# A change to a kernel

A Trainium2 kernel in Tile. Each change is traced through the code before it is run; then its result is given, and at the end why.

## The inputs

From the reference program:

~~~python
D_MODEL = 1024
BATCH = 1
SEQ = 512
DEPTH = 1
EPS = 1e-6
GLA_HEADS = 4
GLA_HDK = 48
GLA_HDV = 96
GLA_DK = GLA_HEADS * GLA_HDK
GLA_DV = GLA_HEADS * GLA_HDV
GLA_LR = 16
GLA_TAU = 16.0
GLA_CHUNK = 64
SB_HEADS = 6
SB_HD = 64
SB_W = SB_HEADS * SB_HD
SB_BLOCK = 128
POOL_WINDOWS = (2, 4, 8, 16)
POOL_GROUPS = 4
POOL_GC = 64
POOL_W = POOL_GROUPS * POOL_GC
POOL_MAX = 16
D_MIX = GLA_DV + SB_W + POOL_W
PROJ_SIZES = (GLA_DK, GLA_DK, GLA_DV, GLA_DV, GLA_LR, SB_W, SB_W, SB_W, POOL_W)
D_PROJ = GLA_DK * 2 + GLA_DV * 2 + GLA_LR + SB_W * 3 + POOL_W
MOE_GROUPS = 4
MOE_EPG = 8
N_EXPERTS = MOE_GROUPS * MOE_EPG
MOE_TOPK = 2
D_EXPERT = 256
PLE_DIM = 256
kernel_name = "hybrid_gla_stickbreak_pool_hmoe"
_drawn_inputs = setup_inputs
def setup_inputs(seed: int = 0) -> dict:
    key = jax.random.key(seed)
    ks = jax.random.split(key, 24)
    L, D = DEPTH, D_MODEL
    nrm = lambda k, shape, s: jax.random.normal(k, shape, jnp.float32) * s
    gain = lambda k, shape: 1.0 + 0.02 * jax.random.normal(k, shape, jnp.float32)
    return {
        "x": nrm(ks[0], (BATCH, SEQ, D), 1.0),
        "p": nrm(ks[1], (DEPTH, BATCH, SEQ, PLE_DIM), 1.0),
        "norm1_g": gain(ks[2], (L, D)),
        "w_in": nrm(ks[3], (L, D, D_PROJ), D ** -0.5),
        "gla_w_lr2": nrm(ks[4], (L, GLA_LR, GLA_DK), GLA_LR ** -0.5),
        "gla_b_lr": nrm(ks[5], (L, GLA_DK), 0.1),
        "gla_norm_g": gain(ks[6], (L, GLA_HDV)),
        "pool_w": nrm(ks[7], (L, POOL_GROUPS, POOL_GC, POOL_GC), POOL_GC ** -0.5),
        "pool_scale": gain(ks[8], (L, POOL_W)),
        "w_out": nrm(ks[9], (L, D_MIX, D), D_MIX ** -0.5),
        "norm2_g": gain(ks[10], (L, D)),
        "router_group_w": nrm(ks[11], (L, D, MOE_GROUPS), D ** -0.5),
        "router_group_b": nrm(ks[12], (L, MOE_GROUPS), 0.01),
        "router_exp_w": nrm(ks[13], (L, D, N_EXPERTS), D ** -0.5),
        "router_exp_b": nrm(ks[14], (L, N_EXPERTS), 0.01),
        "exp_w_gate": nrm(ks[15], (L, N_EXPERTS, D, D_EXPERT), D ** -0.5),
        "exp_w_up": nrm(ks[16], (L, N_EXPERTS, D, D_EXPERT), D ** -0.5),
        "exp_w_down": nrm(ks[17], (L, N_EXPERTS, D_EXPERT, D), D_EXPERT ** -0.5),
        "ple_norm_g": gain(ks[18], (L, D)),
        "ple_gate_w": nrm(ks[19], (L, D, D), D ** -0.5),
        "ple_gate_b": nrm(ks[20], (L, D), 0.01),
        "ple_proj_w": nrm(ks[21], (L, PLE_DIM, D), PLE_DIM ** -0.5),
        "final_norm_g": gain(ks[22], (D,)),
    }
def setup_inputs(seed=0):
    import zlib
    import numpy as np
    out = dict(_drawn_inputs(seed))
    spreads = {}
    factors = {'gla_norm_g': 14.157,
     'pool_scale': 11.63,
     'router_group_b': 8.0,
     'router_exp_b': 18.707,
     'ple_norm_g': 64.0,
     'ple_gate_b': 64.0,
     'final_norm_g': 8.01,
     'norm2_g': 4.388}
    for name, (base, spread) in spreads.items():
        noise = np.random.default_rng([zlib.crc32(name.encode()), seed]).standard_normal(out[name].shape)
        drawn = base * np.exp(spread * noise) if base else spread * noise
        out[name] = __import__('jax').numpy.asarray(drawn.astype(out[name].dtype))
    for name, factor in factors.items():
        out[name] = (out[name] * factor).astype(out[name].dtype)
    return out
~~~

## The kernel

This version passes the check below. Parts that the changes do not touch are left out, as marked.

~~~python
from contextlib import ExitStack, nullcontext
import concourse.bass as bass
import concourse.tile as tile
from concourse import mybir
from concourse._compat import with_exitstack
F32 = mybir.dt.float32
F32R = mybir.dt.float32r
BF = mybir.dt.bfloat16
I32 = mybir.dt.int32
U32 = mybir.dt.uint32
U8 = mybir.dt.uint8
AF = mybir.ActivationFunctionType
ALU = mybir.AluOpType
PSUM = bass.MemoryType.PSUM
P = 128
S = 512
D = 1024
NT = S // P
KC = D // P
EPS = 1e-6
# ... lines 21 to 39 stand in the diff
        i = self.n[use] = self.n.get(use, -1) + 1
        banks = self.USES[use]
        return self.pool.tile([P, 512], F32, name=name, tag=f"b{banks[i % len(banks)]}")
def rsqrt_cols(nc, pool, ms, n, tag, K):
    r = pool.tile([P, n], F32, name=tag, tag=tag, bufs=2)
    nc.gpsimd.tensor_tensor(r, ms, K["mhalf"][:, :n], ALU.pow)
    return r
# ... lines 47 to 49 left out
def out_proj(nc, K, mixh, mixl, hf, t, ks):
    p = K["ps"]("po", "pj")
    n = 0
    ts_, hs = slice(t * P, (t + 1) * P), slice(hf * 512, hf * 512 + 512)
# ... lines 54 to 62 left out
def mixers(ctx, tc, A, K, dbg):
    nc = tc.nc
    V, SC, PE, G = nc.vector, nc.scalar, nc.tensor, nc.gpsimd
    ident, mix, ps = K["ident"], K["mix"], K["ps"]
    sv = mix.tile([P, NT, 512], F32, name="sv", tag="m0")[:, :, :384]
    chunk = {}
    for i, js in ((3, (2, 3)), (1, (4, 5)), (2, (6, 7))):
# ... lines 70 to 75 left out
    pp = pctx.enter_context(tc.tile_pool(name="proj", bufs=1, side="left"))
# ... lines 77 to 93 left out
    sb = sbctx.enter_context(tc.tile_pool(name="sb", bufs=1, side="right"))
# ... lines 95 to 101 left out
    def pj():
        return ps("pj", "pj")
# ... lines 104 to 130 left out
        SC.activation(xh[k], xr[k], AF.Copy, scale=g1[:, k:k + 1])
# ... lines 132 to 149 left out
    ms = pp.tile([P, NT], F32, name="ms")
# ... lines 151 to 156 left out
        for _ in range(n):
            PE.matmul(p, z[:, :P], z, start=True, stop=True)
    def rms_cols():
        pm = ps("pm", "po")
# ... lines 161 to 165 left out
        pr = ps("pr", "po")
# ... lines 167 to 169 left out
    def proj_T(j, blocks, at={}):
# ... lines 171 to 179 left out
        def rest():
            for (_, out, scale), q in zip(blocks, p):
                if isinstance(out, list):
                    for i, o in enumerate(out):
                        V.tensor_tensor(o, q[64 * i:64 * i + 64], R[64 * i:64 * i + 64], ALU.mult)
                elif scale is None:
                    V.tensor_tensor(out, q, R, ALU.mult)
                else:
                    V.scalar_tensor_tensor(out, q, scale, R, ALU.mult, ALU.mult)
        return rest
    def proj_tok(j, out, at={}, lr=None):
        p = [pz() if j == 1 else pj() for _ in range(3)] + [ps("po", "po") if j == 6 else pz()]
# ... lines 192 to 261 left out
        po = ps("po", "po")
# ... lines 263 to 287 left out
        SC.activation(y, p, AF.Copy, scale=pcol[:, 2 + c:3 + c])
# ... lines 289 to 291 left out
        SC.activation(tmp, tmp, AF.Exp, scale=-1.0)
        SC.activation(tmp, tmp, AF.Ln, bias=1.0)
# ... lines 294 to 306 left out
    def qk(j, *which, at={}):
        src = [half("sq")[:, :S] for _ in which]
        out = proj_T(j, [(i, x, 0.125 if kind == "q" else None) for x, (i, kind, c) in zip(src, which)], at)
        def rest():
            out()
            for x, (i, kind, c) in zip(src, which):
                if c not in sqk:
                    sqk[c] = K["eu"].tile([P, 4, S], F32R, name="sqk", tag=f"u{4 + c}")
                for e in range(2):
                    own, other = slice(64 * e, 64 * e + 64), slice(64 - 64 * e, 128 - 64 * e)
                    if kind == "q":
                        q = sqk[c][:, e]
                        SC.activation(q[own], x[own], AF.Copy)
                        V.tensor_tensor(q[other], x[own], q[own].bitcast(F32), ALU.subtract)
                    else:
                        k = sqk[c][:, 2 + e]
                        SC.activation(k[own], x[own], AF.Copy)
                        SC.activation(k[other], x[own], AF.Copy)
                        V.tensor_tensor(skl[own, c], x[own], k[own].bitcast(F32), ALU.subtract)
        return rest
    with tc.manual_schedule(engines={mybir.EngineType.PE}):
        warm(9)
        rest = qk(0, (0, "q", 0), (1, "k", 0), (2, "q", 1), at={7: rms_cols})
# ... lines 330 to 346 left out
        for i, src in enumerate((x[48:64, 0], x[112:, 0], x[48:64, 1])):
# ... lines 348 to 358 left out
    K["wo"] = {}
    for k in WO_EARLY:
        w = K["wo"][k] = K["eu"].tile([P, 2, D], F32R, name="wo", tag=f"u{k}")
        for hf in range(2):
            raw = pp.tile([P, 2, 400], F32, name="wraw", tag="wraw", bufs=3).rearrange("p k n -> p (k n)")[:, :512]
            hs = slice(hf * 512, hf * 512 + 512)
            nc.sync.dma_start(raw, A["w_out"][k][:, hs])
# ... lines 366 to 372 stand in the diff
    parts = (step for t in range(NT) for hf in range(2) for step in out_proj(nc, K, mixh, mixl, hf, t, WO_EARLY))
    def fill(n):
        for _ in range(n):
            next(parts, None)
    gctx = ExitStack()
    gl = gctx.enter_context(tc.tile_pool(name="gl", bufs=1, side="right"))
    E1 = gl.tile([P, 2, S], F32, name="E1")
# ... lines 380 to 395 left out
    pe.enter_context(tc.manual_schedule(engines={mybir.EngineType.PE}))
# ... lines 397 to 469 left out
    def finish(t):
        p = ps("pt", "z")
        for c in range(3):
            PE.transpose(p[:, c * P:(c + 1) * P], o[:, t, c * P:(c + 1) * P], ident)
        pv = p[:, :384].rearrange("p (c n) -> p c n", c=3)
        ts_ = slice(t * P, (t + 1) * P)
        SC.activation(m[:, :, 0, ts_], pv[:, :2], AF.Copy)
        SC.activation(mixh[2][:, ts_], pv[:, 2], AF.Copy)
        V.tensor_tensor(m[:, :, 1, ts_], pv[:, :2], m[:, :, 0, ts_].bitcast(F32), ALU.subtract)
        V.tensor_tensor(mixl[2][:, ts_], pv[:, 2], mixh[2][:, ts_].bitcast(F32), ALU.subtract)
# ... lines 480 to 496 left out
def body(tc, A, out, dbg=None, stage=9):
    nc = tc.nc
    G = nc.gpsimd
    with ExitStack() as ctx:
        K = {}
        per = ctx.enter_context(tc.tile_pool(name="per", bufs=1, side="left"))
        K["mix"] = ctx.enter_context(tc.tile_pool(name="mix", bufs=1, side="right"))
        K["ident"] = per.tile([P, P], F32, name="ident")
        K["mhalf"] = per.tile([P, 16], F32, name="mhalf")
        G.memset(K["mhalf"], -0.5)
        K["eu"] = ctx.enter_context(tc.tile_pool(name="eu", bufs=1, side="left"))
        K["ps"] = Banks(ctx.enter_context(tc.tile_pool(name="ps", bufs=1, space=PSUM)))
# ... lines 509 to 512 left out
def ffn(ctx, tc, A, K, mixh, mixl, out, dbg, stage):
    nc = tc.nc
    V, SC, PE, G = nc.vector, nc.scalar, nc.tensor, nc.gpsimd
    AX = mybir.AxisListType.X
    ident, mix = K["ident"], K["mix"]
    dram = ctx.enter_context(tc.tile_pool(name="dram", bufs=1, space=bass.MemoryType.DRAM))
    ul = ctx.enter_context(tc.tile_pool(name="ul", bufs=1, side="left"))
    cw = ctx.enter_context(tc.tile_pool(name="cw", bufs=1, side="left"))
    mw = ctx.enter_context(tc.tile_pool(name="mw", bufs=1, side="left"))
    ur = ctx.enter_context(tc.tile_pool(name="ur", bufs=1, side="right"))
    h1 = K["h1"]
    ring = [(ul, f"u{i}") for i in range(3, NL)] + [(K["eu"], f"u{k}") for k in WO_EARLY]
# ... lines 525 to 528 left out
    slot_of = {}
    def unit(dt, shape, slot=None):
        slot = slot or ring.pop(0)
        u = slot[0].tile(shape, dt, name="unit", tag=slot[1])
        slot_of[id(u)] = slot, u
        return u
    def free(*us):
        ring.extend(slot_of[id(u)][0] for u in us)
    def big(n, dt=F32, shape=(P, D)):
        return mw.tile(list(shape), dt, name="big", tag=f"big{n}")
    def xt_half(hf, dt=F32):
        return mw.tile([P, 4, P], dt, name="xT", tag=f"xT{hf}")
    order = ExitStack()
    order.enter_context(tc.manual_schedule(engines={mybir.EngineType.SP}))
    g2c = cw.tile([P, KC], F32, name="g2c")
# ... lines 544 to 554 stand in the diff
        raws = [unit(F32, [P, 2, D], slot) for slot in raw_slots]
        for i, k in enumerate(WO_LATE):
            raw = raws[i // 2][:, i % 2]
            nc.sync.dma_start(raw, A["w_out"][k])
            wo[k] = unit(F32R, [P, 2, D], wo_slots[i])
            SC.activation(wo[k][:, 0], raw, AF.Copy)
            (V if i >= 2 else G).tensor_tensor(wo[k][:, 1], raw, wo[k][:, 0].bitcast(F32), ALU.subtract)
    def part(hf, t, ks):
        for _ in out_proj(nc, K, mixh, mixl, hf, t, ks):
            pass
    slab, loads = {}, []
    def load_units(m=96):
        while ring and m and len(slab) < 96:
            n, m = len(slab), m - 1
            n = n - n % 6 + (0, 3, 1, 4, 2, 5)[n % 6]
            slab[n] = unit(F32, [P, 2048])
            loads.append(nc.sync.dma_start(slab[n], A["w_exp"][n // 3, n % 3]).ins)
            if len(loads) > AHEAD:
                tc.add_manual_dep(loads[-1], loads[-1 - AHEAD].name,
                                  mybir.DependencyInfo(mybir.DependencyClass.Sync, mybir.DependencyReason.DATA))
    load_wo()
    load_units(6)
    nc.sync.dma_start(g2c, A["norm2_c"])
    nc.sync.dma_start(rw, A["router_w"])
# ... lines 579 to 587 stand in the diff
    nc.sync.dma_start(pW, A["ple_proj_w"])
    eo = [mix.tile([P, 2, D], F32, name="eo", tag=m) for m in ("m2", "m1")]
    def ple_steps():
        for j in range(8):
            t, hf = j // 2, j % 2
            p = ps("pe", "pe")
# ... lines 594 to 600 stand in the diff
        return [next(ple_left) for _ in range(n)][-1]
# ... lines 602 to 609 stand in the diff
    gp = mw.tile([P, NT, 8], F32, name="gp")
    V.memset(gp, -3.0e38)
    def small(name, n, dt=F32, bufs=2):
        return mw.tile([P, n], dt, name=name, tag=name, bufs=bufs)
    def zt(name):
        return ps(name, "z")
    rt_in = {}
    xg = []
    def route_in(t, hf):
        if hf == 0:
            rt_in[t] = small("ms2", 2), {}, ps("pl", "po")
        ms2, hT, pl = rt_in[t]
        hs = slice(hf * 512, hf * 512 + 512)
        p = zt("xt")
        for k in range(4):
            PE.transpose(p[:, k * P:(k + 1) * P], h1[t][:, (4 * hf + k) * P:(4 * hf + k + 1) * P], ident)
        hT[hf] = xt_half(hf)
# ... lines 627 to 632 stand in the diff
            PE.matmul(pl[:, :36], hT[hf][:, k % 4], rw[:, k], start=(k == 0), stop=(k == KC - 1))
    def route(t):
        (ms2, hT, pl), ms = rt_in[t], small("ms", 1)
        V.tensor_tensor(ms, ms2[:, 0:1], ms2[:, 1:2], ALU.add)
        V.tensor_scalar(ms, ms, 1.0 / D, EPS, ALU.mult, ALU.add)
        r = rsqrt_cols(nc, mw, ms, 1, "rs2", K)
        tn = xg[1] if t == NT - 1 else big(1)
        SC.activation(tn, h1[t], AF.Copy, scale=r)
        nc.sync.dma_start(tnd[t * P:(t + 1) * P, :], tn)
        yield
        lg = small("lg", 32)
        V.scalar_tensor_tensor(gp[:, t, :4], pl[:, :4], r, rb[:, :4], ALU.mult, ALU.add)
        V.scalar_tensor_tensor(lg, pl[:, 4:36], r, rb[:, 4:], ALU.mult, ALU.add)
        yield
        g8, gi = small("g8", 8, bufs=3), small("gi", 8, U32)
        V.max(g8, gp[:, t])
# ... lines 649 to 655 stand in the diff
        V.tensor_scalar(gf, gf, 8.0, None, ALU.mult)
        yield
        pr, ein = small("pr", 32), small("ein", 8)
        V.tensor_tensor(pr.rearrange("p (g e) -> p g e", g=4), lg.rearrange("p (g e) -> p g e", g=4),
                        oh[:, :, None].to_broadcast([P, 4, 8]), ALU.mult)
        yield
        V.tensor_reduce(ein, pr.rearrange("p (g e) -> p e g", g=4), AX, ALU.add)
# ... lines 663 to 665 left out
        yield
        V.max_index(ei, e8, ein)
        yield
        id2 = small("id2", 2, bufs=3)
        V.tensor_scalar(id2, ei[:, 0:2], gf, None, ALU.add)
        yield
# ... lines 672 to 685 stand in the diff
        ge = few[:, 4:]
        V.tensor_scalar(ngm, g8[:, 0:1], -1.0, None, ALU.mult)
        V.tensor_tensor(d, e8[:, 1:2], e8[:, 0:1], ALU.subtract)
        SC.activation(ge, gp[:, t, :4], AF.Exp, bias=ngm, accum_out=gsum)
        SC.activation(ed, d, AF.Exp)
        yield
        wk, den = small("wk", 2), small("den", 1)
# ... lines 693 to 706 left out
    def run(steps, n=99):
        for _ in range(n):
            if next(steps, 0) == 0:
                return False
        return True
    with tc.manual_schedule(engines={mybir.EngineType.PE}):
        for hf in range(2):
# ... lines 714 to 728 left out
        ring.append((mix, "m3"))
        logits(*halves[-3])
        route_in(*halves[-1])
    if dbg:
        for t in range(NT):
            dbg(f"h1{t}", h1[t])
        dbg("posA", posA.rearrange("p t e -> p (t e)"))
# ... lines 736 to 744 stand in the diff
    xTs = {}
    def slot_sums(i, c0, c1):
        p = ps("sl", "ht")
        for t in range(NT):
            PE.matmul(p[:, c0:c1], Dm[i][:, t].rearrange("p e s -> p (e s)"), Rt[:, t, i, c0:c1], start=(t == 0), stop=(t == NT - 1))
        V.tensor_copy(SL[:, i % 4, c0:c1], p[:, c0:c1])
    def one_hot(i, t):
        if t == 0:
# ... lines 753 to 774 stand in the diff
        for k in range(4):
            PE.transpose(p[:, k * P:(k + 1) * P], xg[i % 2][:, (4 * hf + k) * P:(4 * hf + k + 1) * P], ident)
        V.tensor_tensor(xTs[i, hf], p.rearrange("p (a b) -> p a b", a=4),
                        g2c[:, 4 * hf:4 * hf + 4, None].to_broadcast([P, 4, P]), ALU.mult)
    hid_, out_, DTs = {}, {}, {}
    def gate_up(i, between):
        w = [[slab[6 * i + 3 * e + j] for j in range(3)] for e in range(2)]
        gu = ps("gu", "gu")
        for k in range(KC):
            for e in range(2):
                PE.matmul(gu[64 * e:64 * e + 64], xTs[i, k // 4][:, k % 4, 64 * e:64 * e + 64], w[e][k // 4][:, 512 * (k % 4):512 * (k % 4) + 512],
                          start=(k == 0), stop=(k == KC - 1))
            if k < KC - 1:
                between(k)
        sg, hid = mw.tile([P, 256], F32, name="sg", tag="hidT"), cw.tile([P, 256], F32, name="hid", tag="rw")
        SC.activation(sg, gu[:, :256], AF.Silu)
# ... lines 791 to 804 stand in the diff
        hT = mw.tile([P, 2, P], F32, name="hidT", tag="hidT")
        for f in range(2):
            PE.transpose(pT[:, f], hid[:, f * P:(f + 1) * P], ident)
        SC.activation(hT, pT, AF.Copy)
        between(0)
        o = out_[i] = []
        for hf in range(2):
            dn = ps("dn", "dn")
            for f in range(2):
                for e in range(2):
                    PE.matmul(dn[64 * e:64 * e + 64], hT[:, f, 64 * e:64 * e + 64],
                              w[e][2][:, 1024 * f + 512 * hf:1024 * f + 512 * hf + 512],
                              start=(f == 0), stop=(f == 1))
# ... lines 818 to 851 stand in the diff
        steps = [route(t) for t in (NT - 2, NT - 1)]
        run(steps[0], 7)
        ple(PLE[0])
        logits(NT - 1, 0)
        ple(PLE[1])
        logits(NT - 1, 1)
# ... lines 858 to 883 left out
    for hf in range(2):
        gather_T(0, hf)
    done = ple(1)
    with tc.issue_after(done.ins):
        SC.preload_act_table_set("silu_and_others")
    free(pW)
# ... lines 890 to 1083 stand in the diff
                nc.sync.dma_start(w[j], A["w_exp"][bass.ds(e, 1), j].rearrange("o p n -> (o p) n"))
            oc = mw.tile([P, NT], F32, name="oc")
            nc.sync.dma_start(oc, ocd[bass.ds(e, 1)].rearrange("o p n -> (o p) n"))
            for t in range(NT):
                xr = big(0)
                nc.sync.dma_start(xr, tnd[t * P:(t + 1) * P, :])
                xT = [xt_half(hf) for hf in range(2)]
                for hf in range(2):
                    p = ps("xt", "xt")
# ... lines 1093 to 1096 left out
                gu = ps("gu", "gu")
                for k in range(KC):
                    PE.matmul(gu, xT[k // 4][:, k % 4], w[k // 4][:, 512 * (k % 4):512 * (k % 4) + 512], start=(k == 0), stop=(k == KC - 1))
                sg, hid = mw.tile([P, 256], F32, name="sg", tag="hidT"), cw.tile([P, 256], F32, name="hid", tag="rw")
                SC.activation(sg, gu[:, :256], AF.Silu)
                V.scalar_tensor_tensor(hid, sg, oc[:, t:t + 1], gu[:, 256:], ALU.mult, ALU.mult)
                pT = ps("ht", "ht")[:, :256].rearrange("p (f n) -> p f n", f=2)
                hT = mw.tile([P, 2, P], F32, name="hidT", tag="hidT")
                for f in range(2):
                    PE.transpose(pT[:, f], hid[:, f * P:(f + 1) * P], ident)
                SC.activation(hT, pT, AF.Copy)
                for hf in range(2):
                    dn = ps("dn", "dn")
# ... lines 1110 to 1121 stand in the diff
    g = {k: np.asarray(v) for k, v in inp.items()}
    d = {}
    x = g["x"].reshape(S, D)
    d["x"] = x
    d["xT"] = np.ascontiguousarray(x.T.reshape(KC, P, S))
    cols = lambda v: np.ascontiguousarray(v.reshape(-1, P).T)
    d["norm1_g"] = cols(g["norm1_g"])
# ... lines 1129 to 1134 left out
    gq, gk, gvw, gow, glr, sq, sk, svw, pu = parts
# ... lines 1136 to 1157 left out
    gain = np.where(np.arange(P) % 64 < 48, 48 ** -0.5, 0.0)
# ... lines 1159 to 1163 left out
    same = (i[:, None] // 64) == (i[None, :] // 64)
    below, chunk = i[:, None] <= i[None, :], same / 16.0
    d["triangles"] = np.concatenate([-(i[:, None] >= i[None, :]).astype(f), (chunk * below).astype(f)], 1)
    d["mask"] = (i[:, None] % 64 <= i[None, :64]).astype(f)
    d["w_out"] = g["w_out"][0].reshape(KC, P, D)
    d["norm2_c"] = cols(g["norm2_g"])
    rw = np.concatenate([g["router_group_w"][0], g["router_exp_w"][0]], 1)
    d["router_w"] = np.ascontiguousarray(rw.reshape(KC, P, 36).transpose(1, 0, 2))
    d["router_b"] = np.concatenate([g["router_group_b"][0], g["router_exp_b"][0]])
    cm = np.ones((P, 3, P), f)
# ... lines 1174 to 1186 stand in the diff
    d["ple_gate_b"] = g["ple_gate_b"][0]
    d["ple_norm_c"] = cols(g["ple_norm_g"])
    d["final_norm_g"] = g["final_norm_g"]
    ex = np.empty((32, 3, P, 4, 512), f)
    for n, o in (("exp_w_gate", 0), ("exp_w_up", 256)):
        ex[:, :2, :, :, o:o + 256] = g[n][0].reshape(32, 2, 4, P, 256).transpose(0, 1, 3, 2, 4)
    ex[:, 2] = g["exp_w_down"][0].reshape(32, 2, P, D).transpose(0, 2, 1, 3).reshape(32, P, 4, 512)
# ... lines 1194 to 1199 left out
def kernel(**inputs):
# ... lines 1201 to 1205 left out
    arrays, A = {}, {}
    for n, a in packed.items():
        a = np.ascontiguousarray(a)
        arrays[f"in_{n}_dram"] = a
        A[n] = nc.dram_tensor(f"in_{n}_dram", a.shape, mybir.dt.from_np(a.dtype), kind="ExternalInput").ap()
# ... lines 1211 to 1215 left out
~~~

## The check

Each version is built for the chip and then run in the instruction-level simulator with its race detector on. The run must end, and the outputs must be finite and agree with the reference within bounds. A version can fail by a data race, a semaphore race, a deadlock, NaN or inf, wrong values, a read of memory that it has not written, or a refusal by the build. The simulator fills memory that was never written with NaN and refuses most reads of bytes that still belong to an earlier tile. Tile gives a tile its slot at its first write; tiles of one tag take their slots in the order in which the code first writes them, while other ready work may be reordered; a deadlock over slots is found when the kernel is built.

## Change 1, to the kernel above

~~~diff
--- before.py
+++ after.py
@@ -21,19 +21,18 @@
 NWP = 5
 WO_EARLY = (4, 5, 6, 7)
 WO_LATE = (3, 0, 1, 2)
-ON_POOL = (0, 3, 7)
 W_IN = (384, 400, 384, 384, 256, 384, 384)
 FILL = (8, 3, 0, 1, 0, 1, 0, 1, 0, 1, 1, 1, 4, 2, 2, 2, 9)
 PLE = (2, 1, 2, 3, 1, 2)
 AHEAD = 3
-NR, NL = 4, 9
+NR, NL = 1, 9
 CAP = 64
+CAPG = 160
 def bcast(ap, parts=P):
     return bass.AP(tensor=ap.tensor, offset=ap.offset, ap=[[0, parts]] + [list(a) for a in ap.ap])
 class Banks:
-    USES = {"pj": (0, 1, 2), "z": (3, 4, 5, 6), "po": (7,),
-            "pe": (0, 1, 2), "gu": (0, 1), "dn": (2, 3), "sc": (4, 5), "s4": (4, 5, 2, 3), "pg": (0, 1, 2, 3),
-            "xt": (6,), "ht": (7,)}
+    USES = {"pj": (0, 1, 2), "z": (3, 4, 5, 6), "po": (7,), "pe": (0, 1, 2), "gu": (0,), "pg": (1,), "dn": (2, 3),
+            "sc": (4, 5), "s4": (4, 5), "pt": (1, 0, 2), "xt": (6,), "ht": (7,)}
     def __init__(self, pool):
         self.pool, self.n = pool, {}
     def __call__(self, name, use):
@@ -366,7 +365,7 @@
             split(nc, w[:, 0, hs], w[:, 1, hs], raw)
     sbctx.close()
     pctx.close()
-    hp = ctx.enter_context(tc.tile_pool(name="hp", bufs=1, side="left"))
+    hp = K["hp"] = ctx.enter_context(tc.tile_pool(name="hp", bufs=1, side="left"))
     h1 = K["h1"] = [hp.tile([P, D], F32, name=f"h1_{t}") for t in range(NT)]
     for t in range(NT):
         nc.sync.dma_start(h1[t], A["x"][t * P:(t + 1) * P, :])
@@ -544,11 +543,12 @@
     rw = cw.tile([P, KC, 36], F32, name="rw", tag="rw")
     rb = mw.tile([P, 36], F32, name="rb")
     cm = cw.tile([P, 3, P], BF, name="cm")
-    io = cw.tile([P, 104], F32, name="io")
+    io = cw.tile([P, 713], F32, name="io")
     g3c = cw.tile([P, KC], F32, name="g3c")
-    stri, ones, identb = cm[:, 0], cm[:, 1], cm[:, 2]
-    iota32, iota64 = io[:, 0:32], io[:, 32:96]
-    cmf = cw.tile([P, 384], F32, name="cmf", tag="cmf")
+    stri, ones = cm[:, 0], cm[:, 1]
+    iota32, iota64, iotag, iotas = io[:, 0:32], io[:, 32:96], io[:, 104:360], io[:, 361:713]
+    cmf = cw.tile([P, 416], F32, name="cmf", tag="cmf")[:, :384]
+    quads = cw.tile([P, P], F32, name="quads")
     ps = K["ps"]
     wo = K["wo"]
     def load_wo():
@@ -579,9 +579,11 @@
     nc.sync.dma_start(cmf, A["count_m"])
     nc.sync.dma_start(io, A["iotas"])
     nc.sync.dma_start(g3c, A["ple_norm_c"])
+    nc.sync.dma_start(quads, A["quads"])
     load_units(3)
     nc.sync.dma_start(rb, bcast(A["router_b"]))
     load_units(2)
+    hd, eod = dram.tile([S, D], F32, name="hd"), dram.tile([S, D], F32, name="eod")
     pT = big(0)
     nc.sync.dma_start(pT, A["pT"])
     pW = unit(F32, [P, 2, D])
@@ -594,7 +596,9 @@
             for k in range(2):
                 PE.matmul(p, pT[:, k * S + t * P:k * S + (t + 1) * P], pW[:, k, hf * 512:hf * 512 + 512], start=(k == 0), stop=(k == 1))
                 if k:
-                    e = SC.activation(eo[t // 2][:, t % 2, hf * 512:hf * 512 + 512], p, AF.Copy)
+                    e = SC.activation(eo[t // 2][:, t % 2, hf * 512:hf * 512 + 512], p, AF.Copy, scale=0.5)
+                    if hf:
+                        nc.scalar.dma_start(eod[t * P:(t + 1) * P, :], eo[t // 2][:, t % 2])
                 yield e if k else None
     ple_left = ple_steps()
     def ple(n):
@@ -602,8 +606,9 @@
     V.tensor_copy(cm.rearrange("p a b -> p (a b)"), cmf)
     V.tensor_tensor(rw, rw, g2c[:, :, None].to_broadcast([P, KC, 36]), ALU.mult)
     tnd = dram.tile([S, D], F32, name="tnd")
-    Ab = mw.tile([P, NT, 32], BF, name="Ab")
-    pr_ = cw.tile([P, 384], F32, name="pr", tag="cmf")
+    Ab = mw.tile([P, NT, 36], BF, name="Ab")
+    GS = mw.tile([P, NT, 4], F32, name="GS")
+    pr_ = cw.tile([P, 416], F32, name="pr", tag="cmf")
     posA = pr_[:, :128].rearrange("p (t e) -> p t e", t=NT)
     Rt = pr_[:, 128:].bitcast(BF).rearrange("p (t i c) -> p t i c", t=NT, i=16)
     V.tensor_copy(Rt[:, :, :, 6:8], io[:, 96:104].rearrange("p (t o c) -> p t o c", t=NT, o=1).to_broadcast([P, NT, 16, 2]))
@@ -627,6 +632,8 @@
         SC.activation(hT[hf].rearrange("p k n -> p (k n)"), p, AF.Copy)
         junk = mw.tile([P, 512], BF, name="junk", tag="hidT")
         SC.activation(junk, h1[t][:, hs], AF.Square, accum_out=ms2[:, hf:hf + 1])
+        if hf:
+            nc.scalar.dma_start(hd[t * P:(t + 1) * P, :], h1[t])
     def logits(t, hf):
         ms2, hT, pl = rt_in[t]
         for k in range(4 * hf, 4 * hf + 4):
@@ -649,7 +656,7 @@
         yield
         V.max_index(gi, g8, gp[:, t])
         yield
-        gf, oh = small("gf", 1), small("oh4", 4)
+        gf, oh = small("gf", 1), Ab[:, t, 32:36]
         V.tensor_copy(gf, gi[:, 0:1])
         yield
         V.tensor_scalar(oh, iota32[:, :4], gf, None, ALU.is_equal)
@@ -672,14 +679,17 @@
         c0 = small("c0", 32, bufs=3)
         V.tensor_scalar(c0, iota32, id2[:, 0:1], None, ALU.is_equal)
         yield
-        V.scalar_tensor_tensor(Ab[:, t], iota32, id2[:, 1:2], c0, ALU.is_equal, ALU.add)
+        V.scalar_tensor_tensor(Ab[:, t, :32], iota32, id2[:, 1:2], c0, ALU.is_equal, ALU.add)
         chosen[t] = g8, e8, id2, c0
     def position(t):
-        pp = zt("pp")
+        pp, gk, lm = zt("pp"), small("gk", 1), small("lim", 1)
         for j in range(t):
-            PE.matmul(pp[:, :32], ones, Ab[:, j], start=(j == 0), stop=False)
-        PE.matmul(pp[:, :32], stri, Ab[:, t], start=(t == 0), stop=True)
-        V.scalar_tensor_tensor(posA[:, t], Ab[:, t], -1024.0, pp[:, :32], ALU.mult, ALU.add)
+            PE.matmul(pp[:, :36], ones, Ab[:, j], start=(j == 0), stop=False)
+        PE.matmul(pp[:, :36], stri, Ab[:, t], start=(t == 0), stop=True)
+        V.scalar_tensor_tensor(GS[:, t], pp[:, 32:36], 1.0, Ab[:, t, 32:36], ALU.add, ALU.mult, accum_out=gk)
+        V.tensor_scalar(lm, gk, CAPG + 0.5, -1024.0, ALU.is_lt, ALU.mult)
+        V.scalar_tensor_tensor(posA[:, t], Ab[:, t, :32], lm, pp[:, :32], ALU.mult, ALU.add)
+        V.tensor_copy(Rt[:, t, :, 8:9], gk[:, :, None].to_broadcast([P, 16, 1]))
     def weights(t, g8, e8, id2, c0):
         few = small("few", 8, bufs=3)
         ngm, d, ed, gsum = (few[:, i:i + 1] for i in range(4))
@@ -736,9 +746,10 @@
     if stage < 2:
         return
     Dm = {}
-    SL = mw.tile([P, 4, 8], F32, name="SL")
+    SL = mw.tile([P, 4, 9], F32, name="SL")
     wsl = mw.tile([P, 16], F32, name="wsl")
     idx = mw.tile([P, 16], I32, name="idx")
+    idg = mw.tile([P, 4, 2], I32, name="idg")
     xg2 = mix.tile([P, 2, D], F32, name="xg", tag="m0")
     xg += [xg2[:, 0], xg2[:, 1]]
     G.memset(xg[0], 0.0)
@@ -753,22 +764,50 @@
             Dm[i] = mw.tile([P, NT, 2, 64], BF, name="Dm", tag="Dm")
         V.tensor_tensor(Dm[i][:, t], iota64[:, None, :].to_broadcast([P, 2, 64]),
                         posA[:, t, 2 * i:2 * i + 2, None].to_broadcast([P, 2, 64]), ALU.is_equal)
+    def gather(out, src, at, n):
+        G.indirect_dma_start(out=out, out_offset=None, in_=src, in_offset=bass.IndirectOffsetOnAxis(ap=at, axis=0),
+                             bounds_check=n - 1, oob_is_err=False)
     def fetch(i):
-        slot_sums(i, 6 if i < 2 else 0, 8)
+        slot_sums(i, 6 if i < 2 else 0, 9)
         V.scalar_tensor_tensor(idx[:, i:i + 1], SL[:, i % 4, 6:7], 1024.0, SL[:, i % 4, 7:8], ALU.add, ALU.add)
-        G.indirect_dma_start(out=xg[i % 2], out_offset=None, in_=tnd,
-                             in_offset=bass.IndirectOffsetOnAxis(ap=idx[:, i:i + 1], axis=0),
-                             bounds_check=S - 1, oob_is_err=False)
+        gather(xg[i % 2], tnd, idx[:, i:i + 1], S)
     def slots_of(i):
         for t in range(NT):
             one_hot(i, t)
         fetch(i)
     def slot_weights(i):
         if i < 2:
+            for t in range(NT):
+                one_hot(i, t)
             slot_sums(i, 0, 6)
         for e in range(2):
             r = slice(64 * e, 64 * e + 64)
             V.tensor_reduce(wsl[r, i:i + 1], SL[r, i % 4, :6].rearrange("p (c e) -> p e c", e=2)[:, e], AX, ALU.add)
+    quarter = lambda a: a.rearrange("s (q n) -> (s q) n", q=4)
+    grp = {}
+    def group(g):
+        p = ps("sg", "ht")
+        for t in range(NT):
+            Dg = mw.tile([P, 256], BF, name="Dg", tag="Dg", bufs=2)
+            V.tensor_scalar(Dg, iotag, GS[:, t, g:g + 1], None, ALU.is_equal)
+            for c in range(2):
+                PE.matmul(p[:, 2 * c:2 * c + 2], Dg[:, P * c:P * c + P], Rt[:, t, 0, 6:8], start=(t == 0 and c == 0),
+                          stop=(t == NT - 1), skip_group_check=True)
+        no, sg = small("no", 2), small("sg", 4)
+        V.tensor_copy(sg, p[:, :4])
+        s2 = sg.rearrange("p (c k) -> p c k", k=2)
+        V.scalar_tensor_tensor(no, s2[:, :, 0], 1024.0, s2[:, :, 1], ALU.add, ALU.add)
+        V.tensor_copy(idg[:, g, 0:1], no[:, 0:1])
+        V.scalar_tensor_tensor(idg[:, g, 1:2], no[:, 1:2], 4.0, io[:, 360:361], ALU.mult, ALU.add)
+        hg, eg = (K["hp"].tile([P, D], F32, name=n, tag=f"h1_{j + g % 2}") for n, j in (("hg", 0), ("eg", 2)))
+        hx, ex = (mw.tile([P, 256], F32, name=n, tag=n, bufs=2) for n in ("hx", "ex"))
+        for x in ((hg, eg, hx, ex) if g < 2 else ()):
+            G.memset(x, 0.0)
+        gather(hg, hd, idg[:, g, 0:1], S)
+        gather(hx, quarter(hd), idg[:, g, 1:2], 4 * S)
+        gather(eg, eod, idg[:, g, 0:1], S)
+        gather(ex, quarter(eod), idg[:, g, 1:2], 4 * S)
+        grp[g] = hg, eg, hx, ex
     def gather_T(i, hf):
         xTs[i, hf] = xt_half(hf)
         p = ps("xt", "dn" if hf else "xt")
@@ -791,14 +830,9 @@
         V.scalar_tensor_tensor(hid, sg, wsl[:, i:i + 1], gu[:, 256:], ALU.mult, ALU.mult)
         hid_[i] = w, hid
         between(KC - 1)
-    def onehot_T(i):
-        pD = ps("pD", "xt").bitcast(BF)[:, :512].rearrange("p (t n) -> p t n", t=NT)
-        for t in range(NT):
-            PE.transpose(pD[:, t], Dm[i][:, t].rearrange("p e s -> p (e s)"), identb)
-        def rest():
-            DTs[i] = mw.tile([P, NT, P], F32R, name="DT", tag="DT") if i < 15 else xt_half(0, F32R)
-            SC.activation(DTs[i], pD, AF.Copy)
-        return rest
+    def places(i):
+        DTs[i] = mw.tile([P, 352], F32R, name="DT", tag="DT", bufs=2)
+        V.tensor_scalar(DTs[i], iotas, SL[:, i % 4, 8:9], None, ALU.is_equal)
     def down(i, between=lambda n: None):
         w, hid = hid_[i]
         pT = ps("ht", "ht")[:, :256].rearrange("p (f n) -> p f n", f=2)
@@ -818,34 +852,125 @@
             o2 = big(hf, F32R, (P, 2, 512))
             oh, ol = o2[:, 0], o2[:, 1]
             SC.activation(oh, dn, AF.Copy)
-            if hf:
-                between(2)
             V.tensor_tensor(ol, dn, oh.bitcast(F32), ALU.subtract)
             o.append((oh, ol))
-            if not hf:
-                between(1)
-    def scatter(i, j, use="sc"):
-        DT, o, t, hf = DTs[i], out_[i], j // 2, j % 2
-        sc = ps("sc", use)
+    def scatter(i, hf):
+        sc = ps("sc", "sc")
         for q in range(2):
-            PE.matmul(sc, DT[:, t], o[hf][q], start=(q == 0), stop=(q == 1))
-        y = h1[t][:, 512 * hf:512 * hf + 512]
-        return lambda: V.tensor_tensor(y, y, sc, ALU.add)
-    gr, gw = [], {}
-    def gate_load():
+            PE.matmul(sc, DTs[i][:, :P], out_[i][hf][q], start=(q == 0), stop=(q == 1))
+        y = grp[i // 4][0][:, 512 * hf:512 * hf + 512]
+        V.tensor_tensor(y, y, sc, ALU.add)
+    def scatter_x(i):
+        sc = ps("sc", "sc")[:, :256]
+        for q in range(4):
+            for n in range(2):
+                PE.matmul(sc, DTs[i][:, 224 - 32 * q:352 - 32 * q], out_[i][q // 2][n][:, 256 * (q % 2):256 * (q % 2) + 256],
+                          start=(q + n == 0), stop=(q + n == 4))
+        y = grp[i // 4][2]
+        V.tensor_tensor(y, y, sc, ALU.add)
+    gr, rows = [], []
+    def load_last():
         for j in range(4):
             gr.append(unit(F32, [P, 2, D]))
             nc.sync.dma_start(gr[j], A["ple_gate_w"][:, 2 * j:2 * j + 2])
-    def gate_hi(k):
-        w = gw[k] = unit(F32R, [P, 2, D], gw_slots[k])
-        SC.activation(w[:, 0], gr[k // 2][:, k % 2], AF.Copy, scale=g3c[:, k:k + 1])
-    def gate_lo(k):
-        w, raw, g = gw[k], gr[k // 2][:, k % 2], g3c[:, k:k + 1]
-        if k in ON_POOL:
-            G.tensor_tensor(raw, raw, g.to_broadcast([P, D]), ALU.mult)
-            G.tensor_tensor(w[:, 1], raw, w[:, 0].bitcast(F32), ALU.subtract)
+        rows.append(unit(F32, [P, 2, D]))
+        nc.sync.dma_start(rows[0][:, 0], bcast(A["ple_gate_b"]))
+        nc.sync.dma_start(rows[0][:, 1], bcast(A["final_norm_g"]))
+        rows.append(mw.tile([P, 2, 256], F32, name="rowsx"))
+        nc.sync.dma_start(rows[1], A["rows_x"].rearrange("p (a n) -> p a n", a=2))
+    def mean_sq(ms, m):
+        if ms is None:
+            ms = small("ms", 1)
+            V.tensor_scalar(ms, m, 1.0 / D, EPS, ALU.mult, ALU.add)
         else:
-            V.scalar_tensor_tensor(w[:, 1], raw, g, w[:, 0].bitcast(F32), ALU.mult, ALU.subtract)
+            V.scalar_tensor_tensor(ms, m, 1.0 / D, ms, ALU.mult, ALU.add)
+        return ms
+    def junk(n):
+        return mw.tile([P, 512], BF, name="junk", tag="junk")[:, :n]
+    def mix_in(p, r, b, e, h, o, gain, m):
+        n, g = p.shape[-1], o
+        V.scalar_tensor_tensor(g, p, r, b, ALU.mult, ALU.add)
+        SC.activation(g, g, AF.Tanh, scale=0.5)
+        V.scalar_tensor_tensor(g, g, 1.0, e, ALU.add, ALU.mult)
+        V.tensor_tensor(g, g, h, ALU.add)
+        SC.activation(junk(n), g, AF.Square, accum_out=m)
+        V.tensor_tensor(g, g, gain, ALU.mult)
+    def turn(h, hT, hf, use="xt"):
+        p = ps("xt", use)
+        for k in range(4):
+            PE.transpose(p[:, k * P:(k + 1) * P], h[:, (4 * hf + k) * P:(4 * hf + k + 1) * P], ident)
+        V.tensor_tensor(hT[:, 4 * hf:4 * hf + 4], p.rearrange("p (a b) -> p a b", a=4),
+                        g3c[:, 4 * hf:4 * hf + 4, None].to_broadcast([P, 4, P]), ALU.mult)
+    def rms(h):
+        m2 = small("pm", 2)
+        for hf in range(2):
+            SC.activation(junk(512), h[:, hf * 512:hf * 512 + 512], AF.Square, accum_out=m2[:, hf:hf + 1])
+        return rsqrt_cols(nc, mw, mean_sq(mean_sq(None, m2[:, 0:1]), m2[:, 1:2]), 1, "rsp", K)
+    def rms_x(m, tag):
+        p = ps("qs", "ht")[:, :1]
+        PE.matmul(p, quads, m, start=True, stop=True)
+        return rsqrt_cols(nc, mw, mean_sq(None, p), 1, tag, K)
+    def finish(h, e, store, pieces=((0, 0, 512), (1, 0, 512)), use="pg", other=None):
+        hT = mw.tile([P, KC, P], F32, name="hT", tag="hT")
+        ot = mw.tile([P, D], F32, name="ot", tag="ot")
+        m, ms = small("lm", 4), None
+        for hf in range(2):
+            turn(h, hT, hf)
+            yield
+        r = rms(h)
+        for j, (hf, c, n) in enumerate(pieces):
+            if j == 1 and other:
+                yield from other
+            hs = slice(hf * 512 + c, hf * 512 + c + n)
+            p = ps("pg", use)[:, :n]
+            for k in range(KC):
+                PE.matmul(p, hT[:, k], gr[k // 2][:, k % 2, hs], start=(k == 0), stop=(k == KC - 1))
+                if k < KC - 1:
+                    yield
+            mix_in(p, r, rows[0][:, 0, hs], e[:, hs], h[:, hs], ot[:, hs], rows[0][:, 1, hs], m[:, j:j + 1])
+            ms = mean_sq(ms, m[:, j:j + 1])
+            if j < len(pieces) - 1:
+                yield
+        r = rsqrt_cols(nc, mw, ms, 1, "rsl", K)
+        SC.activation(ot[:, :512], ot[:, :512], AF.Copy, scale=r)
+        V.tensor_scalar(ot[:, 512:], ot[:, 512:], r, None, ALU.mult)
+        store(ot)
+        yield
+    def scattered(dst, at, n):
+        def store(o):
+            G.indirect_dma_start(out=dst, out_offset=bass.IndirectOffsetOnAxis(ap=at, axis=0), in_=o, in_offset=None,
+                                 bounds_check=n - 1, oob_is_err=False)
+        return store
+    def finish_x(h, e, store, use="pg"):
+        hT = mw.tile([P, 2, P], F32, name="hTx", tag="hTx")
+        m = small("lmx", 2)
+        p = ps("xt", "xt")[:, :256].rearrange("p (c n) -> p c n", c=2)
+        for c in range(2):
+            PE.transpose(p[:, c], h[:, c * P:(c + 1) * P], ident)
+        V.tensor_tensor(hT.rearrange("p c (q r) -> p c q r", q=4), p.rearrange("p c (q r) -> p c q r", q=4),
+                        g3c.rearrange("p (q c) -> p c q", c=2)[:, :, :, None].to_broadcast([P, 2, 4, 32]), ALU.mult)
+        SC.activation(junk(256), h, AF.Square, accum_out=m[:, 0:1])
+        yield
+        r = rms_x(m[:, 0:1], "rspx")
+        p = ps("pgx", use)[:, :256]
+        for q in range(4):
+            for c in range(2):
+                k = 2 * q + c
+                for w in range(4):
+                    PE.matmul(p[32 * w:32 * w + 32], hT[:, c, 32 * q:32 * q + 32], gr[k // 2][:, k % 2, 256 * w:256 * w + 256],
+                              start=(k == 0), stop=(k == KC - 1))
+            if q < 3:
+                yield
+        o = mw.tile([P, 256], F32, name="ox", tag="ox")
+        mix_in(p, r, rows[1][:, 0], e, h, o, rows[1][:, 1], m[:, 1:2])
+        yield
+        r = rms_x(m[:, 1:2], "rslx")
+        V.tensor_scalar(o, o, r, None, ALU.mult)
+        store(o)
+    def last(g, **how):
+        hg, eg, hx, ex = grp[g]
+        x = finish_x(hx, ex, scattered(quarter(out), idg[:, g, 1:2], 4 * S), how.get("use", "pg"))
+        return finish(hg, eg, scattered(out, idg[:, g, 0:1], S), other=x, **how)
     order.enter_context(tc.manual_schedule(engines={mybir.EngineType.PE}))
     with tc.manual_schedule(engines={mybir.EngineType.DVE}):
         position(1)
@@ -890,194 +1015,69 @@
     hold = dram.tile([1, 1], I32, name="hold")
     nc.sync.dma_start(hold, idx[:1, 1:2])
     load_units()
+    ending = iter(())
     def between(i):
         def go(k):
-            if i > 0 and k in (3, 5, 7):
-                scatter(i - 1, k - 3)()
-                scatter(i - 1, k - 2)()
+            if i > 0 and k == 3:
+                scatter(i - 1, 0)
+                scatter(i - 1, 1)
+            if i > 0 and k == 5:
+                scatter_x(i - 1)
             if k == (0 if i else 3) and i + 2 < 16:
                 slots_of(i + 2)
             if k == 4:
-                for t in range(NT):
-                    one_hot(i, t)
+                places(i)
             if k == (2 if i > 1 else 6):
                 slot_weights(i)
             if k == 5 and i + 1 < 16:
                 gather_T(i + 1, 0)
+            if k == 6 and (i == 0 or i % 4 == 3) and i < 15:
+                group((i + 1) // 4)
+            if k == 7:
+                if i + 1 < 16:
+                    gather_T(i + 1, 1)
+                run(ending, 3)
         return go
-    def behind(i):
-        rest = []
-        def go(n):
-            if n == 0:
-                rest.append(onehot_T(i))
-            if n < 2 and i > 0:
-                scatter(i - 1, 6 + n)()
-            if n == (0 if i == 15 else 1):
-                rest[0]()
-        return go
-    ends = ExitStack()
     for i in range(16):
-        if i == 15:
-            ends.enter_context(tc.manual_schedule(engines={mybir.EngineType.Activation, mybir.EngineType.DVE}))
         gate_up(i, between(i))
         free(*(slab[6 * i + n] for n in (0, 3, 1, 4)))
+        load_units(0 if i == 1 else 96)
+        down(i, lambda n: run(ending, 3))
+        free(slab[6 * i + 2], slab[6 * i + 5])
+        if i == 0:
+            ring += [(mix, "m1"), (mix, "m2")]
+        if i == 1:
+            load_last()
         load_units()
-        if i < 15:
-            gather_T(i + 1, 1)
-            down(i, behind(i))
-        free(slab[6 * i + 2], slab[6 * i + 5])
-        load_units()
-        if i == 14:
-            gate_load()
-            rows = mix.tile([P, 2, D], F32, name="rows", tag="m0")
-            nc.sync.dma_start(rows[:, 0], bcast(A["ple_gate_b"]))
-            nc.sync.dma_start(rows[:, 1], bcast(A["final_norm_g"]))
-    ring += [slot_of[id(u)][0] for u in gr]
-    gw_slots, tT_slots, ov_slots = ring[:KC], ring[KC + 1:KC + 1 + NT], ring[KC + 1 + NT:KC + NT + 4]
-    junk = unit(F32, [P, 2, 512], ring[KC])
-    h3s = unit(F32, [P, 4, 512], ring[KC + NT + 4])
-    def mean_sq(ms, m):
-        if ms is None:
-            ms = small("ms", 1)
-            V.tensor_scalar(ms, m, 1.0 / D, EPS, ALU.mult, ALU.add)
-        else:
-            V.scalar_tensor_tensor(ms, m, 1.0 / D, ms, ALU.mult, ALU.add)
-        return ms
-    hT, rh = {}, {}
-    def turn(t, hf):
-        if hf == 0:
-            hT[t] = unit(F32R, [P, 2, D], tT_slots[t])
-        p = ps("xt", "xt" if hf else "ht")
-        for k in range(4):
-            PE.transpose(p[:, k * P:(k + 1) * P], h1[t][:, (4 * hf + k) * P:(4 * hf + k + 1) * P], ident)
-        hs = slice(hf * 512, hf * 512 + 512)
-        SC.activation(hT[t][:, 0, hs], p, AF.Copy)
-        return lambda: V.tensor_tensor(hT[t][:, 1, hs], p, hT[t][:, 0, hs].bitcast(F32), ALU.subtract)
-    def rms(t):
-        m2 = small("pm", 2)
-        for hf in range(2):
-            SC.activation(junk[:, hf], h1[t][:, hf * 512:hf * 512 + 512], AF.Square, accum_out=m2[:, hf:hf + 1])
-        ms = mean_sq(mean_sq(None, m2[:, 0:1]), m2[:, 1:2])
-        rh[t] = rsqrt_cols(nc, mw, ms, 1, "rsp", K)
-    def prep(t):
-        for hf in range(2):
-            turn(t, hf)()
-        rms(t)
-    def gate(t, p, k, hs, ab, start, stop):
-        ks = slice(k * P, k * P + P)
-        for n, (a, b) in enumerate(ab):
-            PE.matmul(p, hT[t][:, a, ks], gw[k][:, b, hs], start=start and n == 0, stop=stop and n == len(ab) - 1)
-    def finish(t, pieces, first=lambda j, p, hs: None):
-        m, ms, ot = small("lm", 4), None, big(t % 2)
-        h3 = [h3s[:, 2 * (t % 2) + hf] for hf in range(2)]
-        for j, (hf, c, n, p) in enumerate(pieces):
-            hs = slice(hf * 512 + c, hf * 512 + c + n)
-            first(j, p, hs)
-            g = h3[hf][:, c:c + n]
-            V.scalar_tensor_tensor(g, p, rh[t], rows[:, 0, hs], ALU.mult, ALU.add)
-            SC.activation(g, g, AF.Sigmoid)
-            V.tensor_tensor(g, g, eo[t // 2][:, t % 2, hs], ALU.mult)
-            V.tensor_tensor(g, g, h1[t][:, hs], ALU.add)
-            SC.activation(junk[:, hf, c:c + n], g, AF.Square, accum_out=m[:, j:j + 1])
-            V.tensor_tensor(ot[:, hs], g, rows[:, 1, hs], ALU.mult)
-            ms = mean_sq(ms, m[:, j:j + 1])
-        r = rsqrt_cols(nc, mw, ms, 1, "rsl", K)
-        SC.activation(ot[:, :512], ot[:, :512], AF.Copy, scale=r)
-        nc.scalar.dma_start(out[t * P:(t + 1) * P, :512], ot[:, :512])
-        V.tensor_scalar(ot[:, 512:], ot[:, 512:], r, None, ALU.mult)
-        nc.sync.dma_start(out[t * P:(t + 1) * P, 512:], ot[:, 512:])
-    def last(t, at={}):
-        def products(j, p, hs):
-            for k in range(KC):
-                at.get((j, k), int)()
-                gate(t, p, k, hs, ((0, 0), (0, 1), (1, 0)), k == 0, k == KC - 1)
-        pieces = [(0, 0, 512), (1, 0, 512)] if t < NT - 1 else [(0, 0, 512), (1, 0, 256), (1, 256, 256)]
-        finish(t, [(hf, c, n, ps("pg", "pg")[:, :n]) for hf, c, n in pieces], products)
-    def tail(t0):
-        for t in range(t0, NT):
-            last(t, {(0, 4): lambda: prep(t + 1)} if t + 1 < NT else {})
-    def sums(*js):
-        for j in js:
-            scatter(15, j, "s4")()
-    def behind_hid(n):
-        behind(15)(n)
-        if n == 1:
-            gate_hi(0)
-            gate_lo(0)
-        if n == 2:
-            sums(0)
-    pg = [ps("pg", "pg") for _ in range(2)]
-    def gate_0(k, ab):
-        for hf in range(2):
-            gate(0, pg[hf], k, slice(hf * 512, hf * 512 + 512), ab, k == 0 and ab[0] == (0, 0), k == KC - 1 and ab[0] == (0, 1))
-    def early(*ks):
-        for k in ks:
-            gate_0(k, ((0, 0), (1, 0)))
-    down(15, behind_hid)
-    sums(2)
-    add = scatter(15, 4, "s4")
-    gate_hi(1)
-    lo = [turn(0, 0)]
-    sums(1)
-    lo[0]()
-    add()
-    sums(6, 3)
-    gate_hi(2)
-    lo.append(turn(0, 1))
-    early(0)
-    gate_lo(1)
-    lo[1]()
-    gate_hi(3)
-    gate_lo(3)
-    early(1)
-    sums(5)
-    gate_hi(4)
-    gate_lo(2)
-    early(2)
-    gate_lo(4)
-    early(3)
-    gate_hi(5)
-    sums(7)
-    gate_hi(6)
-    gate_lo(5)
-    early(4, 5)
-    gate_hi(7)
-    gate_lo(6)
-    gate_lo(7)
-    rms(0)
-    early(6)
-    lo = [turn(1, hf) for hf in range(2)]
-    early(7)
-    for f in lo:
-        f()
-    rms(1)
-    for k in range(KC):
-        gate_0(k, ((0, 1),))
-    SC.preload_act_table_set("sigmoid_and_others")
-    finish(0, [(hf, 0, 512, pg[hf]) for hf in range(2)])
-    ends.close()
-    if dbg:
-        for t in range(NT):
-            dbg(f"h2{t}", h1[t])
-    tail(1)
+        if i % 4 == 3 and i < 15:
+            run(ending)
+            ending = last(i // 4)
+    for hf in range(2):
+        scatter(15, hf)
+    scatter_x(15)
+    run(last(3, use="pt", pieces=((0, 0, 512), (1, 0, 256), (1, 256, 256))))
     order.close()
-    cws = mw.tile([P, NT, 32], F32, name="cws", tag="DT")
+    ov_slots = ring[:4]
+    cws = mw.tile([P, NT, 32], F32, name="cws", tag="Dm")
     cwe = cws.rearrange("p t (i e) -> p t i e", e=2)
     V.tensor_tensor(cwe, Rt[:, :, :, 0:2], Rt[:, :, :, 2:4], ALU.add)
     V.tensor_tensor(cwe, cwe, Rt[:, :, :, 4:6], ALU.add)
-    V.scalar_tensor_tensor(cws, posA, CAP - 1024.0, cws, ALU.is_ge, ALU.mult)
+    cwo = mw.tile([P, NT, 32], F32, name="cwo", tag="hx", bufs=2)
+    V.scalar_tensor_tensor(cwo, posA, CAP - 1024.0, cws, ALU.is_ge, ALU.mult)
     om, on = mw.tile([P, 1], BF, name="om"), mw.tile([1, 1], I32, name="on")
     omx = small("omx", 1)
-    V.tensor_reduce(omx, cws, mybir.AxisListType.XY, ALU.max)
+    V.tensor_reduce(omx, cwo, mybir.AxisListType.XY, ALU.max)
     V.tensor_scalar(om, omx, 0.0, None, ALU.is_gt)
     po = ps("pov", "xt")
     PE.matmul(po[:1, :1], om, ones[:, :1], start=True, stop=True)
     V.tensor_copy(on, po[:1, :1])
     n_over = nc.values_load(on[0:1, 0:1], min_val=0, max_val=P)
+    acc = [K["hp"].tile([P, D], F32, name="acc", tag=f"h1_{t}") for t in range(NT)]
     def overflow():
         ocd = dram.tile([32, P, NT], F32, name="ocd")
         for t in range(NT):
             nc.sync.dma_start(ocd.rearrange("e p t -> p e t")[:, :, t], cws[:, t])
+            nc.sync.dma_start(acc[t], hd[t * P:(t + 1) * P, :])
         with tc.For_i(0, 32, 1) as e:
             w = [unit(F32, [P, 2048], ov_slots[j]) for j in range(3)]
             for j in range(3):
@@ -1110,12 +1110,15 @@
                     for f in range(2):
                         PE.matmul(dn, hT[:, f], w[2][:, 1024 * f + 512 * hf:1024 * f + 512 * hf + 512],
                                   start=(f == 0), stop=(f == 1))
-                    y = h1[t][:, 512 * hf:512 * hf + 512]
+                    y = acc[t][:, 512 * hf:512 * hf + 512]
                     V.tensor_tensor(y, y, dn, ALU.add)
+        for t in range(NT):
+            ts_ = slice(t * P, t * P + P)
+            et = unit(F32, [P, D], ov_slots[3])
+            nc.sync.dma_start(et, eod[ts_, :])
+            run(finish(acc[t], et, lambda o: nc.sync.dma_start(out[ts_, :], o)))
     with tc.If(n_over > 0):
         overflow()
-        prep(0)
-        tail(0)
 def pack(inp):
     import numpy as np
     f = np.float32
@@ -1174,13 +1177,22 @@
     cm[:, 0] = i[:, None] < i[None, :]
     cm[:, 2] = np.eye(P)
     d["count_m"] = cm.reshape(P, 384)
-    io = np.zeros((P, 104), f)
+    io = np.zeros((P, 713), f)
+    io[:, 104:232] = np.arange(1, 129)
+    io[:, 232:360] = np.tile(np.arange(129, 161), 4)
+    io[:, 360] = i // 32
+    io[:, 361:] = -9
+    io[:, 361:489] = np.arange(1, 129)
+    io[:, 585:617] = np.arange(129, 161)
     io[:, :32] = np.arange(32)
     io[:, 32:96] = np.where(np.arange(64) < CAP, np.arange(64) - 1024, 9999)
     for t in range(NT):
         io[:, 96 + 2 * t] = i
         io[:, 97 + 2 * t] = 128 * t - 1024
     d["iotas"] = io
+    d["quads"] = (i[:, None] % 32 == i[None, :] % 32).astype(f)
+    four = lambda v: np.repeat(v.reshape(4, 256), 32, 0)
+    d["rows_x"] = np.concatenate([four(g["ple_gate_b"][0]), four(g["final_norm_g"])], 1)
     d["pT"] = np.ascontiguousarray(g["p"][0, 0].T.reshape(2, P, S).transpose(1, 0, 2)).reshape(P, 2 * S)
     d["ple_proj_w"] = np.ascontiguousarray(g["ple_proj_w"][0].reshape(2, P, D).transpose(1, 0, 2))
     d["ple_gate_w"] = np.ascontiguousarray(g["ple_gate_w"][0].reshape(KC, P, D).transpose(1, 0, 2))
~~~

### Trace

1. The hunks in order.
- Constants: `NR` 4 to 1, `CAPG = 160`; `gu` keeps bank 0, `pg` bank 1, new `pt` (1, 0, 2).
- `K["hp"]` is exported so that tags `h1_0..3` can be reused.
- `io` grows to 713 columns, `cmf` to 416; `quads` is new.
- DRAM tiles `hd`, `eod`; `eo` is halved and stored to `eod`; `h1[t]` is stored to `hd`.
- `Ab` has 36 columns, `GS` is new; `position` writes `gk`, `lm`, `Rt[..., 8:9]`.
- `SL` has 9 columns; `idg`, `gather`, `group` are new.
- `places` replaces `onehot_T`; `scatter`, `scatter_x` add into group tiles.
- `finish`, `finish_x`, `last` are new generators; the main loop runs `ending`.
- The overflow path uses `cwo`, `acc`; `pack` adds `quads`, `rows_x` and iota columns.

2. `Rt` shape. 416 − 128 = 288 fp32 = 576 bf16 = 4 × 16 × 9, so c = 9 and column 8 exists. `gk` is the 1-based rank within the group. Ranks up to 256 are exact in bf16, and only ranks up to 160 are placed. `slot_sums(i, .., 9)` fills `SL[..., 8]` before `places(i)`. At k == 0 of pair i, `fetch(i+2)` writes slot (i+2)%4, which differs from i%4.

3. `group(g)` in bank 7. Only `t == 0 and c == 0` starts. The c = 1 columns 2:4 find clear bits and overwrite at t = 0, then add. The Trainium skill (PSUM — Partial Sum Buffer) gives this idiom for disjoint columns with one first flag. An empty slot sums to 0, so `no` = 1024 > 511. The quarter index is 4096 + q > 2047. Both are skipped by `bounds_check`. A filled slot gives p + 128t − 1024 + 1024. Rows skipped in the gather hold the memset for g < 2. For g ≥ 2, `hg`, `eg`, `hx`, `ex` are fresh tiles with no memset, so do skipped rows count as written? They hold earlier bytes. Whether the simulator counts an indirect gather as writing the whole output is not shown by the printed lines, so this stays an open risk.

4. Tags `h1_j`. `group(0)` at i = 0, k = 6 takes `h1_0` and `h1_2`, whose last readers are in routing. `group(1)` at i = 3 takes `h1_1`, `h1_3`. `group(2)` at i = 7, k = 6 takes `h1_0` again, so `last(0)` must be fully issued by then. `last(0)` is created after i = 3. Its yields: `finish` has 2 + 7 + 1 + 7 + 1 = 18; `finish_x` has 1 + 3 + 1 = 5; total 23. Each pair runs at least 6 steps (k = 7 and `between(0)`). i = 4, 5, 6 give 18 steps, if `down` has no further call in the left-out lines.

5. Following those 18 steps. Steps 1–2 are the turns. Steps 3–9 are piece 0; step 10 is its `mix_in`. Steps 11–15 are the yields of `finish_x`; step 15 issues its `mix_in`. Step 16 runs `rms_x`, the store and piece 1 at k = 0. Steps 17–18 reach k = 2. The `mix_in` of piece 1, which reads `h[:, hs]` and `e[:, hs]` of group 0, comes at step 23. That is in i = 7: steps 19–21 at k = 7, steps 22–24 in `down(7)`. `group(2)` is issued before it. Its gather into `h1_0` waits for the release. Does anything needed by step 23 wait on that gather? The PE matmuls of `group` read only `Dg` and `Rt`. The gathers are on GpSimd, outside the PE and SP manual orders. `rsqrt_cols` for `rsl` is GpSimd work, but it follows the `mix_in` within step 23. Step 23 needs `r` from `rms(h)`, issued at step 3. The first reader of the new `hg` is `scatter(8, 0)` at i = 9. No cycle forms over these tags.

6. Bank 1 (`pg`). Piece 0 is drained at step 10. `pgx` is written and drained by step 15, and piece 1 follows. No other use names bank 1 during the loop. In the last call `pt` gives banks 1, 0, 2, 1 in turn, each drained in order. In `finish_x`, each quadrant w starts at k = 0 and stops at k = 7, and the quadrants are independent groups.

7. `scatter` order at a group edge. At i = 4, `ending = last(0)` is first advanced at k = 7. `scatter(3, ·)` at k = 3 and `scatter_x(3)` at k = 5 come before it. `DTs` has `bufs=2`: `DTs[i-1]` is read at k = 5, after `DTs[i]` is written at k = 4, which two slots hold.

8. `scatter_x` layout. `iotas` begins at column 361, so ranks 129..160 sit at offset 585 − 361 = 224. The window `224 - 32q` places them at output partitions 32q..32q+31. For q = 3 the window is 128:256, clear of ranks 1..128. This matches `quarter` rows 4·token + q, with `io[:, 360] = i // 32`.

9. `scatter_x` flags. The line is `start=(q + n == 0), stop=(q + n == 4)`. The pairs run (0,0), (0,1), (1,0), (1,1), (2,0), (2,1), (3,0), (3,1), with sums 0, 1, 1, 2, 2, 3, 3, 4. The start falls only on the first and the stop only on the last, so the group is well formed.

10. `finish_x` maths. The transpose gives `p[:, c]` = [feature c·128+f, (q r)]. The gain `g3c` viewed `(q c)` picks k = 2q + c. `hT[:, c, 32q:32q+32]` against `gr[k//2][:, k%2]` sums over all 1024 features into quadrant w. `quads` sums the four quarters of a token. `0.5·eo·(tanh(x/2)+1)` equals sigmoid · eo. `rows_x` matches partitions 32w.

11. Overflow. `router_group_b` has spread 0.08 against logits scaled by `norm2_g` 4.4, so groups are near 128 ± 10. A rank above 160 is unlikely. A token ranked above 160 gets `lm` = 0 and `posA` ≥ 0, which raises `cwo`. The branch recomputes all tokens from `hd` with the full `cws`, so it is consistent either way. `finish` without `other` skips the `yield from`.

12. Engines and space. `nc.scalar.dma_start` copies fp32 to fp32 with no cast. `gf`-to-`oh` now writes bf16 in SBUF. `V.tensor_tensor(pr, lg, oh)` mixes dtypes on SBUF inputs that start at partition 0. New SBUF is about 2.4 + 0.5 + 4 + 4 + 4 + 2.8 + 2 + 3 KiB, against three `NR` units dropped (24 KiB if each is 8 KiB). The total cannot be formed from the printed lines. `ring` gains `m1`, `m2` after their `eod` stores, which Tile orders.

13. Weighing. No printed line yields a fault that is certain. The riskiest new access is the gather into fresh `h1_0`/`h1_2` in `group(2)` without a memset, while `last(0)` is still open. The slot side closes with step 5. The stale rows never reach `out`, since `scattered` carries `bounds_check=n - 1`. The simulator's view of skipped rows remains possible as G, then a slot deadlock or lack of space. In step 3 the skipped rows of `hg` for g = 2 are read by `V.tensor_tensor(y, y, sc, ALU.add)` in `scatter(8, 0)`. With groups near 128 ± 10 and `hx` holding ranks 129..160, most `hx` rows are skipped on every run, and they still hold the earlier tile's bytes. That read is met on every schedule, so the forecast is a refused read of an earlier tile's data.

Verdict before the run: it reads memory that it has not written, or goes out of bounds (chance of passing: 42 in 100).

### Result

The version passed the check. It also gave the right result on a Trainium2 chip.

## Why change 1 passed

A near version deadlocked:

~~~text
DeadlockException: Deadlock detected!
Tile unit_5282 (needed by I-5283, InstDMACopy from kernel.py::1119) is waiting for a slot of tag 'u3' of pool 'ul' (bufs=1); all of that tag's slots are held by unit_5213.
Tile xT_5047 (needed by I-5025, BassTileLoopBlock from kernel.py::1082) is waiting for a slot of tag 'xT0' of pool 'mw' (bufs=1); all of that tag's slots are held by cws_4984.
If the tiles on a line above must be live at the same time, raise bufs= for their tag or give some of them another tag.
  line 1222, in kernel: with tile.TileContext(nc, schedule_with_timeline_sim=True) as tc:
~~~

From that version to this one (the hunks that bear on the fault; 7 others are left out):

~~~diff
--- before.py
+++ after.py
@@ -1060,9 +1059,9 @@
     order.close()
     ov_slots = ring[:4]
-    cws = mw.tile([P, NT, 32], F32, name="cws", tag="xT0")
+    cws = mw.tile([P, NT, 32], F32, name="cws", tag="Dm")
     cwe = cws.rearrange("p t (i e) -> p t i e", e=2)
     V.tensor_tensor(cwe, Rt[:, :, :, 0:2], Rt[:, :, :, 2:4], ALU.add)
     V.tensor_tensor(cwe, cwe, Rt[:, :, :, 4:6], ALU.add)
-    cwo = mw.tile([P, NT, 32], F32, name="cwo", tag="xT1")
+    cwo = mw.tile([P, NT, 32], F32, name="cwo", tag="hx", bufs=2)
     V.scalar_tensor_tensor(cwo, posA, CAP - 1024.0, cws, ALU.is_ge, ALU.mult)
     om, on = mw.tile([P, 1], BF, name="om"), mw.tile([1, 1], I32, name="on")
~~~

The most exposed access is in `group(g)`. For g ≥ 2, `hg, eg, hx, ex` get no memset, and `gather` with `bounds_check=n - 1, oob_is_err=False` skips empty slots, whose indices are 1024 and 4096 + q. Those rows were zeroed for g < 2 and later hold only finite values. The passing run shows that the simulator accepted their reads. `scattered` skips the same rows, so they never reach `out`.

The slot side is held by `cws = mw.tile(..., tag="Dm")`. The near version had `tag="xT0"`. `cws` is written before `tc.If` and read inside `overflow()`, and the `For_i` loop there takes `xt_half(hf)`, which uses tag `xT0` in pool `mw` with bufs=1. The message names this pair: xT_5047, needed by the loop block I-5025, waits for 'xT0', which cws_4984 holds. The rule comes from the message: tiles that must be live at the same time need separate tags or more bufs. The printed overflow lines use neither `Dm` nor `hx`, so the new tags of `cws` and `cwo` avoid that pair.

The 'u3' line (unit_5282 waiting on unit_5213) likely follows from the blocked loop. Tile found the deadlock while building, so no program reached a chip. A version with only the tags changed was not run.

The trace in hindsight. Step 13 went wrong: "That read is met on every schedule, so the forecast is a refused read of an earlier tile's data." Step 3 had left open "Whether the simulator counts an indirect gather as writing the whole output". Step 13 treated that unknown as a refusal, right after stating "No printed line yields a fault that is certain."

The printed code showed that the reading is harmless in value. The gather's `out=out` names the whole tile, the g < 2 memset leaves finite bytes, and `scattered` drops those rows. Finite values do not settle whether the simulator refuses bytes of an earlier tile. Only the whole-tile `out=out` bears on that, and it favoured a pass.

Step 11 checked the overflow values but no step checked the tags of `cws` and `cwo` against `xt_half` inside the loop, which was the real slot risk. In step 5, the `rms(h)` call runs in the third advance of `finish`, which agrees with the code. Step 4 was wrong that `last(0)` "must be fully issued by then": only 18 of its 23 steps are issued before `group(2)`, as step 5 then counted, and the version built and passed.

To carry over. When a tile written before `tc.If` is read inside it, check that its tag is not also allocated in the branch's loop with bufs=1. In this kernel, rows skipped by a bounds-checked gather into a reused slot were read without refusal, so an open question of that kind does not by itself support forecasting a failure.
